# A change to a kernel

A Trainium2 kernel in raw Bass. Each change is traced through the code before it is run; then its result is given, and at the end why.

## The inputs

From the reference program:

~~~python
D_MODEL = 2048
BATCH = 1
SEQ = 256
DEPTH = 1
HG_HEADS = 8
HG_KDIM = 128
HG_VDIM = 128
HG_QF = HG_HEADS * HG_KDIM
HG_WIDTH = HG_HEADS * HG_VDIM
HG_CHUNK = 64
AT_HEADS = 16
AT_KV_HEADS = 2
AT_HEAD_DIM = 64
AT_GROUP = AT_HEADS // AT_KV_HEADS
AT_WIDTH = AT_HEADS * AT_HEAD_DIM
AT_KV_WIDTH = AT_KV_HEADS * AT_HEAD_DIM
WINDOW = 128
BLOCK = 128
D_FF = 4 * D_MODEL
EPS = 1e-6
SPLIT_SIZES = (HG_QF, HG_QF, HG_WIDTH, HG_WIDTH, AT_WIDTH, AT_KV_WIDTH, AT_KV_WIDTH, D_MODEL, D_MODEL)
D_IN = sum(SPLIT_SIZES)
N_DIFF_HEADS = 8
DIFF_QK_DIM = 64
DIFF_V_DIM = 2 * DIFF_QK_DIM
N_DSA_HEADS = 8
DSA_HEAD_DIM = 128
N_IDX_HEADS = 16
IDX_DIM = 64
INDEX_TOPK = 256
D_FF_2 = ((8 * D_MODEL // 3 + 255) // 256) * 256
ROPE_THETA = 500000.0
ROPE_FRACTION = 4
Q_BLOCK = 128
ADA_CHUNKS = 6
RMS_EPS = 1e-6
DIFF_Q = N_DIFF_HEADS * 2 * DIFF_QK_DIM
DIFF_K = N_DIFF_HEADS * 2 * DIFF_QK_DIM
DIFF_V = N_DIFF_HEADS * DIFF_V_DIM
DSA_Q = N_DSA_HEADS * DSA_HEAD_DIM
IDX_K = IDX_DIM
def setup_inputs(seed=0):
    out = dict(first_inputs(seed))
    for name, value in second_inputs(seed + 1).items():
        if name != "x":
            out[name + "_2"] = value
    return out
def setup_inputs(seed=0):
    import zlib
    import numpy as np
    out = dict(_drawn_inputs(seed))
    spreads = {}
    factors = {'q_norm': 3.48,
     'k_norm': 3.366,
     'sinks': 6.792,
     'g_attn_pre_2': 3.259,
     'g_attn_post_2': 4.676,
     'g_ffn_pre_2': 3.479,
     'g_ffn_post_2': 4.841,
     'lambda_q1_2': 64.0,
     'lambda_k1_2': 200.0,
     'lambda_q2_2': 4.103,
     'g_diff_sub_2': 5.543}
    for name, (base, spread) in spreads.items():
        noise = np.random.default_rng([zlib.crc32(name.encode()), seed]).standard_normal(out[name].shape)
        drawn = base * np.exp(spread * noise) if base else spread * noise
        out[name] = __import__('jax').numpy.asarray(drawn.astype(out[name].dtype))
    for name, factor in factors.items():
        out[name] = (out[name] * factor).astype(out[name].dtype)
    return out
~~~

## The kernel

This version passes the check below. Parts that the changes do not touch are left out, as marked.

~~~python
from contextlib import ExitStack
import numpy as np
import concourse.bass as bass
from concourse import mybir
F32 = mybir.dt.float32
F32R = mybir.dt.float32r
I32 = mybir.dt.int32
ACT = mybir.ActivationFunctionType
ALU = mybir.AluOpType
AX = mybir.AxisListType
P = 128
T = 256
D = 2048
# ... lines 14 to 19 left out
QT = (slice(0, P), slice(P, SC))
# ... lines 21 to 29 left out
    def __init__(self, before, steps, wide=None):
# ... lines 31 to 72 left out
def build(nc, x, norm_mix, w_in, lb_logits, hg_norm, q_norm, k_norm, sinks, w_hg_out, w_at_out,
# ... lines 74 to 82 left out
    with ctx:
# ... lines 84 to 95 left out
        xin = at("xin", [P, 2, D], F32, 124)
        xn = at("xn", [P, 2, D], F32, 140)
# ... lines 98 to 119 left out
        spread_in = [(at("spread_in0", [52, 1024], F32, 168), slice(0, 1024)),
                     (at("spread_in1", [52, 256], F32, 122.5), slice(1024, 1280))]
# ... lines 122 to 126 left out
        rows2 = at("rows2", [NCOL, P], F32, 203)
        dup = at("dup", [P, 2, P], F32, 202.5)
        cols = at("cols", [P, NCOL + 96], F32, 203.5)
        mod = at("mod", [P, 96], F32, 204.5)
        ada_part = at("ada_part", [P, 4, 8], F32, 204.875)
        ada_quarters = at("ada_quarters", [P, 4, 8], F32, 204.375)
        ada_turned = at("ada_turned", [P, 1024], F32, 180)
        sm_cols = at("sm_cols", [P, 256], F32, 205)
        factors = at("factors", [52, T], F32R, 206)
        lam_in = at("lam_in", [P, 4, 64], F32, 206)
        ada_ring = [ada_w[:, 0, :], ada_w[:, 1, :], ada_more[:, 0, :], ada_more[:, 1, :]]
        bada = cols[:, NCOL:NCOL + 96]
        csil = sm_cols[:, 0:16]
        lbc, omlb = sm_cols[:, 16:24], sm_cols[:, 24:32]
        eps = sm_cols[:, 32:33]
        half_pi = sm_cols[:, 33:34]
        qgain = sm_cols[:, 34:35]
        gdiff = sm_cols[:, 35:36]
        neglam = sm_cols[:, 36:37]
        lamd = sm_cols[:, 38:40]
        lame = sm_cols[:, 40:42]
# ... lines 148 to 153 stand in the diff
        gf = sm_cols[:, 112:128]
        mx = sm_cols[:, 128:144].rearrange("p (b n) -> p b n", b=2)
        nmx = sm_cols[:, 144:160].rearrange("p (b n) -> p b n", b=2)
        su = sm_cols[:, 160:176].rearrange("p (b n) -> p b n", b=2)
        es = sm_cols[:, 176:192].rearrange("p (b n) -> p b n", b=2)
        rs = sm_cols[:, 192:208].rearrange("p (b n) -> p b n", b=2)
        mx4, nmx4, su4, es4, rs4 = (sm_cols[:, c:c + 16].rearrange("p (b n) -> p b n", b=4)
                                    for c in (128, 144, 160, 176, 192))
        row_sq = [sm_cols[:, 128 + 8 * i:136 + 8 * i] for i in range(5)]
        row_sum = [sm_cols[:, 168 + 2 * i:170 + 2 * i] for i in range(5)]
        row_root = [sm_cols[:, 178 + 2 * i:180 + 2 * i] for i in range(5)]
        m8 = sm_cols[:, 208:224].rearrange("p (b n) -> p b n", b=2)
        iw = sm_cols[:, 224:256].rearrange("p (b n) -> p b n", b=2)
        cum = at("cum", [P, 8, T], F32, 96)
        ea = at("ea", [P, 4, T], F32, 104)
        eb = at("eb", [P, 4, T], F32, 108)
        ec = at("ec", [P, 4, T], F32, 112)
        ed = at("ed", [P, 4, T], F32, 116)
        hmask = at("hmask", [P, T], I32, 120)
        scan1 = at("scan1", [P, T], F32, 121)
# ... lines 174 to 181 left out
        vtd = at("vtd", [P, 2, 8, P], F32, 172)
        vts = at("vts", [P, 2, P], F32, 121)
        rl = at("rl", [P, 4, SC], F32, 112)
        sc = at("sc", [P, SC], F32, 118)
        selm = at("selm", [P, SC], F32, 119.5)
        rolled = at("rolled", [P, 4, 2, T], F32, 184)
        posi = at("posi", [P, T], I32, 180)
        ang = at("ang", [P, T], F32, 181)
        rnd = at("rnd", [P, T], F32, 182)
        red = at("red", [P, T], F32, 183)
        ps = ctx.enter_context(nc.psum_tensor("ps", [P, 8, 512], F32))
        sems = {}
        def sem(name):
            if name not in sems:
                sems[name] = ctx.enter_context(nc.semaphore(name))
            return sems[name]
        raw_loaded = [sem(f"raw_loaded{i}") for i in range(RAW_SLOTS)]
        wh_ready, wl_ready, half_used = sem("wh_ready"), sem("wl_ready"), sem("half_used")
        tile_done, half_copied, tile_summed = sem("tile_done"), sem("half_copied"), sem("tile_summed")
        ada_loaded = [sem(f"ada_loaded{i}") for i in range(4)]
# ... lines 202 to 208 stand in the diff
            return v[:, k0:k0 + (kt or v.shape[1]), :]
        win, win2 = kview(w_in), kview(w_in_2)
        G_HG, G_AT = 5376, 5376 + D
        @block.sync
        def _(sp):
            slots = raw[:].rearrange("p s (k n) -> p s k n", k=KT_PANEL)
            def load(p, slot, parts):
                sp.wait_ge(wl_ready, 2 * p + 2)
                for n, (c0, width, src) in enumerate(parts):
                    inc = 16 if n < len(parts) - 1 else PANEL_INC - 16 * n
                    sp.dma_start(slots[:, slot, :, c0:c0 + width], src).then_inc(raw_loaded[slot], inc)
# ... lines 220 to 226 stand in the diff
                sp.dma_start(dst, src).then_inc(signal, 16)
            def small_arrays():
                small(rows1[:], b_ada_2[0].rearrange("(r p) -> r p", p=P), vectors_loaded)
                for c, v in ((C_NFFN, norm_ffn), (C_GAPRE, g_attn_pre_2),
                             (C_GAPOST, g_attn_post_2), (C_GFPRE, g_ffn_pre_2), (C_GFPOST, g_ffn_post_2),
                             (C_C, c_2), (C_LB, lb_logits), (C_HG, hg_norm), (C_GD, g_diff_sub_2)):
                    r = v.rearrange("a (r p) -> (a r) p", p=P)
                    small(rows2[c:c + r.shape[0], :], r, vectors_loaded)
                for h in range(2):
                    small(rows2[C_QN:C_QN + 1, 64 * h:64 * h + 64], q_norm, vectors_loaded)
                    small(rows2[C_KN:C_KN + 1, 64 * h:64 * h + 64], k_norm, vectors_loaded)
                for i, v in enumerate((lambda_q1_2, lambda_k1_2, lambda_q2_2, lambda_k2_2)):
                    small(lam_in[:, i, :], v.to_broadcast([P, 64]))
                small(posi[:], positions_2.to_broadcast([P, T]))
                small(invf, k_invf)
                small(sink_b, sinks.to_broadcast([P, 16]))
                small(sel[:], k_sel)
                small(mask[:], k_alibi)
                small(rot[:], k_rot)
                sp.dma_start(hmask[:], k_hmask).then_inc(sem("masks_loaded"), 16)
                sp.dma_start(scan1[:], k_scan).then_inc(sem("masks_loaded"), 16)
# ... lines 248 to 316 left out
            for q in range(4):
                sp.wait_ge(sem("row_updated"), 8 + 2 * q + 1)
                sp.dma_start(out[0, 0:P, 512 * q:512 * q + 512], x_back[:, 0, 512 * q:512 * q + 512]
                             ).then_inc(sem("out_stored"), 16)
            sp.wait_ge(sem("out_stored"), 128)
# ... lines 322 to 332 left out
        ROPE_AT = dict(zip((20, 22, 28, 29, 30, 31, 36, 38, 44, 46, 51, 53, 58, 59, 66, 68, 74, 75), range(18)))
        ROLL_AT = dict(zip((18, 20, 26, 27, 28, 29, 34, 36, 42, 44, 49, 51, 56, 57, 64, 66, 72, 73), range(18)))
# ... lines 335 to 337 left out
        def half(m):
            return slice(64 * (m % 2), 64 * (m % 2) + 64)
# ... lines 340 to 342 left out
        SWA = vsems("swa")
# ... lines 344 to 358 left out
        def _(pe):
            def step(p, dp, t, dt, tiles, rhs, panels=4, split=None, after={}):
                pe.wait_ge(tile_summed, 4 * (t + dt) + 4)
                last = len(tiles) - 1
                for h in range(2 * panels):
# ... lines 364 to 381 left out
                    if h in after:
                        after[h]()
            def across(a, p, panels, b, lhs, split=None, after={}):
                last = 2 * panels - 1
                for h in range(2 * panels):
# ... lines 387 to 390 left out
                    for i in range(2):
                        sums = ps[:, b + i, :]
                        for kk in range(2):
                            k = 2 * h + kk
                            hi, lo = lhs(k, i * P), lhs(k, T + i * P)
                            w = slice(512 * kk, 512 * kk + 512)
# ... lines 397 to 402 left out
                    if h in after:
                        after[h]()
# ... lines 405 to 444 left out
                                              start=(n == ns[0] and a == 0), stop=(n == ns[-1] and a == 1))
                    mm.then_inc(sem("pair_summed"), 1)
            def pair_spreads(ns, banks, part=None):
                pe.wait_ge(sem("set_inverted"), PN_SETS.index(ns) + 1)
                for i, n in enumerate(ns):
                    if part is not None and n not in part:
                        continue
                    if i >= len(banks):
                        pe.wait_ge(sem("pair_normed"), n - len(banks) + 1)
                    for a in range(2):
                        c = P * (pair_norms[n][2] + a)
                        mm = nc.tensor.matmul(ps[:, banks[i % len(banks)], a * T:(a + 1) * T],
                                              spread[:, c:c + P], factors[:], start=True, stop=True)
                    mm.then_inc(sem("pair_spread"), 1)
            def first_turn(j):
                pe.wait_ge(sem("x_normed"), 2 * (j // 2) + 2)
                if j >= 4:
                    pe.wait_ge(sem("hs_lo"), 2 * (j - 4) + 2)
                for a in range(2):
                    for t in range(2):
# ... lines 465 to 472 stand in the diff
                nc.tensor.transpose(ps[:, 4, 0:96], rows1[:], ident[0:96, 0:96])
                nc.tensor.transpose(ps[:, 4, P:P + NCOL], rows2[:], ident[0:NCOL, 0:NCOL]
# ... lines 475 to 484 stand in the diff
            for i in range(1, 3):
                for s in range(2):
                    step(4 * s, 8 * i, s, 2 * i, FULL, from_hs)
            for s in range(6, 10):
                step(4 * s, 0, s, 0, FULL, from_hs)
            def query_sums():
                pe.wait_ge(tile_summed, 4 * 11 + 4)
                pair_sums(PN_Q, 4)
            step(40, 0, 10, 0, FULL[:2], from_hs, after={3: query_sums})
            def hg_turn(h):
                e = h % 4
                pe.wait_ge(sem("hg_prepared"), 4 * h + 4)
                if h == 0:
                    pe.wait_ge(sem("pair_normed"), 4)
                else:
                    pe.wait_ge(sem("hg_tok"), h)
                    pe.wait_ge(sem("hg_att"), h)
                for i in range(2):
                    nc.tensor.transpose(ps[:, 4, i * P:(i + 1) * P], z[:, Z_HI + h, i * P:(i + 1) * P], ident[:])
                for i in range(2):
# ... lines 505 to 644 left out
            for d in range(4):
                if d in (0, 2):
                    pe.wait_ge(tile_summed, 4 * LF1.step + 4 + 2 * d)
                across(d, L4.panel + 4 * d, 4, (4, 6, 0, 2)[d], mixed_part,
                       split=(sem("hs_lo"), ND * FILL_MIXED) if d == 0 else None,
                       after={2: out_turn_after(d - 1)} if d else {})
            def ffn_chunk(c):
                t = LF1.step + 4 * c
                for s in range(4):
# ... lines 654 to 659 left out
                    step(LF1.panel + 4 * s, 32 * c, t + s, 0, FULL, from_hs,
                         split=(sem("hs_lo"), ND * FILL_FFN) if (c, s) == (0, 0) else None,
                         after={2: out_turn_after(3), 4: factors_across} if (c, s) == (0, 0) else {})
# ... lines 663 to 794 left out
            step(L7.panel, 0, L7.step, 0, FULL, from_hs, split=(sem("hs_lo"), ND * FILL_A),
                 after={h: turn_after(0, 4 + h) for h in range(4)})
# ... lines 797 to 829 left out
            for s in range(4):
# ... lines 831 to 834 left out
                across(20 + s, L8A.panel + 2 * s, 2, 2 * (s % 2), dsa_part,
                       after={h: heads_after(88 + 4 * s + h) for h in range(4)})
# ... lines 837 to 846 left out
            for c in range(3):
# ... lines 848 to 850 left out
                for s in range(steps):
# ... lines 852 to 859 left out
                    step(up + 4 * s, 0, t + s, 0, FULL, from_hs, split=(sem("hs_lo"), ND * FILL_F) if first else None,
                         after={h: turn_after(1, 4 + h) for h in range(4)} if first else {})
# ... lines 862 to 868 left out
        def _(act):
            def feed(h, dp):
                if h >= N_HALVES:
                    return
                slot, q = (h // 2) % RAW_SLOTS, h % 2
                if q == 0:
                    act.wait_ge(raw_loaded[slot], PANEL_INC * (h // 8 + 1) + PANEL_INC // 4 * dp)
                act.wait_ge(half_used, h + 2 * dp + 1)
                nc.scalar.activation(wh[:, h % WH_SLOTS, :], raw[:, slot, HALF * q:HALF * (q + 1)], ACT.Copy
                                     ).then_inc(wh_ready, 1)
                at_half = h + 2 * dp - 4
                if at_half == 2 * LG.panel + 50:
                    act.wait_ge(sem("swa_out_lo"), 8)
                for n in ADA_LOADED.get(at_half, []):
                    ada_load(n)
                if at_half in ADA_OUT:
                    m = ADA_OUT[at_half]
                    act.wait_ge(ada_folded, m + 2)
                    act.dma_start(ada_spill[m], ada_part[:].rearrange("p i j -> p (i j)")).then_inc(ada_spilled, 16)
                if at_half in ADA_BACK:
                    m = ADA_BACK[at_half]
                    act.wait_ge(ada_spilled, 16 * (m + 1))
                    if m:
                        act.wait_ge(ada_read, m)
                    quarters = ada_spill[m].rearrange("(r c) (i j) -> c r i j", r=4, i=4)
                    for i in range(4):
                        act.dma_start(ada_quarters[32 * i:32 * i + 32, :, :], quarters[:, :, i, :]
                                      ).then_inc(ada_back, 16)
# ... lines 897 to 911 left out
            def row_squares(i, x, d, ready, n, junk=unused):
                for r in range(2):
# ... lines 914 to 916 left out
                    nc.scalar.activation(junk[:, r, :], x[:, r, 512 * d:512 * d + 512], ACT.Square,
                                         accum_out=row_sq[i][:, 4 * r + d:4 * r + d + 1]
# ... lines 919 to 929 left out
            def last_steps():
                for d in range(4):
                    p = L4.panel + 4 * d
                    for h in range(8):
                        feed(2 * p + h + 4, 0)
# ... lines 935 to 950 left out
                    else:
                        act.wait_ge(half_used, 2 * p_end + 4)
                    nc.scalar.activation(dst[:, r, 512 * d:512 * d + 512], ps[:, b + r, :], ACT.Copy
                                         ).then_inc(across_copied, 1)
            def pair_squares(ns):
                for n in ns:
                    if n >= 2:
                        act.wait_ge(sem("pair_summed"), n - 1)
                    t0 = pair_norms[n][0]
                    nc.scalar.activation(psq[:, n % 2, :, :], z[:, t0:t0 + 2, :], ACT.Square
                                         ).then_inc(sem("pair_squared"), 1)
            def pair_roots(ns, b):
                act.wait_ge(sem("pair_summed"), ns[-1] + 1)
                if ns[0]:
                    act.wait_ge(sem("pair_spread"), ns[0])
                nc.scalar.activation(rstd[0:20, 1, :], ps[0:20, b, 0:T], ACT.Sqrt, bias=eps[0:20, :],
                                     scale=1.0 / 64).then_inc(sem("set_rooted"), 1)
            act.dma_start(ident[:], k_ident).then_inc(sem("ident_loaded"), 16)
            act.dma_start(rows2[C_NMIX:C_NMIX + ND, :], norm_mix.rearrange("a (r p) -> (a r) p", p=P)
                          ).then_inc(sem("ident_loaded"), 16)
# ... lines 971 to 983 stand in the diff
                for a in range(2):
                    k = 2 * j + a
# ... lines 986 to 994 stand in the diff
                nc.scalar.activation(lbc, lbc, ACT.Exp).then_inc(sem("setup_funcs"), 1)
                nc.scalar.activation(lame, lamd, ACT.Exp).then_inc(sem("setup_funcs"), 1)
            def trig_table(w):
                act.wait_ge(sem("angle_ready"), w + 1)
                nc.scalar.activation(trig[:, w, 1, :], red[:], ACT.Sin).then_inc(sem("trig_made"), 1)
                nc.scalar.activation(trig[:, w, 0, :], red[:], ACT.Abs).then_inc(sem("trig_made"), 1)
                act.wait_ge(sem("trig_made"), 3 * w + 2)
                nc.scalar.activation(trig[:, w, 0, :], trig[:, w, 0, :], ACT.Sin, bias=half_pi, scale=-1.0
                                     ).then_inc(sem("trig_made"), 1)
# ... lines 1004 to 1011 stand in the diff
                                             ).then_inc(sem("cols_ready"), 1)
                        nc.scalar.activation(bada, ps[:, 4, 0:96], ACT.Copy).then_inc(sem("cols_ready"), 1)
                        act.dma_start(dup[:], k_dup).then_inc(sem("masks_loaded"), 16)
                    if (s, h) == (1, 1):
                        setup_funcs()
                    if s == 1 and h in (3, 7):
                        trig_table(h // 4)
                copy_halves(s, 0, 4 * s + 4, 0)
            def two_steps(lay, i):
                for s in range(2):
                    p, t = lay.panel + 4 * s, lay.step + s
                    for h in range(8):
                        feed(2 * p + h + 4, 8 * i)
                    copy_halves(t, 2 * i, p + 4, 8 * i)
            for i in range(1, 3):
                two_steps(L1, i)
            def hg_exps(lo, n, shifted):
                b = slice(lo % 4, lo % 4 + n)
                act.wait_ge(sem("hg_shifted"), shifted)
                nc.scalar.activation(eb[:, b, :], ea[:, b, :], ACT.Exp, scale=-1.0).then_inc(sem("hg_exp"), 1)
# ... lines 1032 to 1037 left out
            for s in range(6, 11):
                for h in range(8):
                    if (s, h) == (10, 7):
                        copy_halves(10, 0, 44, 0, widths=(P, P))
                    feed(8 * s + h + 4, 0)
# ... lines 1043 to 1081 left out
            def swa_exps(u):
                act.wait_ge(SWA["maxed"], u + 1)
                for j in range(2):
                    for qt in range(2):
                        p = smw1[:, u % 4, j, QT[qt]]
                        i = 2 * j + qt
                        nc.scalar.activation(p, p, ACT.Exp, bias=nmx4[:, u % 4, i:i + 1],
                                             accum_out=su4[:, u % 4, i:i + 1]).then_inc(SWA["expd"], 1)
# ... lines 1090 to 1145 left out
            for s in range(8):
                for h in range(8):
                    if h == 7:
                        gates_out(s)
                    feed(2 * (LG.panel + 4 * s) + h + 4, 0)
# ... lines 1151 to 1153 left out
            def outputs(s):
                p, t = LY.panel + 2 * s, LY.step + s
                for h in range(4):
                    feed(2 * p + h + 4, 0)
# ... lines 1158 to 1172 left out
            def hidden(c):
                for s in range(4):
                    p, t = LF1.panel + 4 * s, LF1.step + 4 * c + s
                    for h in range(8):
                        feed(2 * p + h + 4, 32 * c)
# ... lines 1178 to 1198 left out
            def down(c):
                for d in range(4):
                    p = LF1.panel + 16 + 4 * d
                    for h in range(8):
                        feed(2 * p + h + 4, 32 * c)
# ... lines 1204 to 1237 left out
            def exps(v, u):
                act.wait_ge(v["maxed"], u + 1)
                for j in range(2):
                    for qt in range(2):
                        p = smw1[:, u % 4, j, QT[qt]]
                        i = 2 * j + qt
                        nc.scalar.activation(p, p, ACT.Exp, bias=nmx4[:, u % 4, i:i + 1],
                                             accum_out=su4[:, u % 4, i:i + 1]).then_inc(v["expd"], 1)
# ... lines 1246 to 1339 left out
            for s in range(3):
                for h in range(8):
                    feed(2 * (L7.panel + 4 * s) + h + 4, 0)
# ... lines 1343 to 1352 left out
            for i in range(8):
                p = L7N.panel + 4 * i
                for h in range(8):
                    if h == 7:
                        narrow_out(i)
                    feed(2 * p + h + 4, 0)
                    heads_of_second(2 * (p - L7.panel) + h)
            for s in range(4):
                p = L8A.panel + 2 * s
                for h in range(4):
                    feed(2 * p + h + 4, 0)
# ... lines 1364 to 1367 left out
            for s in range(4):
                p = L8B.panel + 2 * s
                for h in range(4):
                    feed(2 * p + h + 4, 0)
# ... lines 1372 to 1380 left out
            def gated(p, t, u):
                for h in range(8):
                    feed(2 * p + h + 4, 0)
# ... lines 1384 to 1392 left out
            for c in range(2):
                for s in range(8):
                    gated(LF2.panel + 48 * c + 4 * s, LF2.step + 8 * c + s, (16 * c, 2 * s))
                for d in range(4):
                    p = LF2.panel + 48 * c + 32 + 4 * d
                    for h in range(8):
                        feed(2 * p + h + 4, 0)
# ... lines 1400 to 1412 left out
            for d in range(4):
                p = LF2.panel + 120 + 3 * d
                for h in range(6):
                    feed(2 * p + h + 4, 0)
# ... lines 1417 to 1425 left out
        def _(dve):
# ... lines 1427 to 1432 left out
            def feed(h, dp):
                if h >= N_HALVES:
                    return
                slot, q = (h // 2) % RAW_SLOTS, h % 2
                dve.wait_ge(wh_ready, h + 2 * dp + 1)
                nc.vector.tensor_tensor(wl[:, h % WH_SLOTS, :], raw[:, slot, HALF * q:HALF * (q + 1)],
                                        wh[:, h % WH_SLOTS, :], ALU.subtract).then_inc(wl_ready, 1)
                at_half = h + 2 * dp - 4
                if at_half in ADA_FOLDED:
                    ada_fold(ADA_FOLDED[at_half])
                if at_half in ADA_CLOSED:
                    ada_close(ADA_CLOSED[at_half])
                if at_half in ADA_ADDED:
                    ada_add(ADA_ADDED[at_half] // 16, ADA_ADDED[at_half] % 16)
            def ada_add(chunk, k):
# ... lines 1448 to 1451 left out
                else:
                    dve.wait_ge(ada_used, 16 * chunk + k + 4)
                    ins = nc.vector.scalar_tensor_tensor(out=ada_acc[:], in0=ada_ring[k % 4], scalar=csil[:, k:k + 1],
                                                         in1=ada_acc[:], op0=ALU.mult, op1=ALU.add)
                ins.then_inc(ada_used, 1)
            def ada_fold(chunk):
# ... lines 1458 to 1461 left out
                nc.vector.tensor_reduce(ada_part[:].rearrange("p i j -> p j i"),
                                        ada_turned[:].rearrange("p (j i c) -> p j i c", i=4, c=32), AX.X, ALU.add
                                        ).then_inc(ada_folded, 1)
            def ada_close(chunk):
                dve.wait_ge(ada_back, 64 * (chunk + 1))
                sums = mod[:, 8 * chunk:8 * chunk + 8]
                link(nc.vector.tensor_reduce(sums, ada_quarters[:].rearrange("p r j -> p j r"), AX.X, ALU.add))
                nc.vector.tensor_tensor(sums, sums, bada[:, 8 * chunk:8 * chunk + 8], ALU.add).then_inc(ada_read, 1)
            def total(t, dt, n, dst, m=P, inc=1):
                dve.wait_ge(half_copied, 4 * (t + dt) + n + 1)
                nc.vector.tensor_tensor(dst, ps[0:m, bank(t, n), 0:T], te[0:m, n, :], ALU.add
# ... lines 1473 to 1482 left out
            def last_steps():
                for d in range(4):
                    for h in range(8):
                        feed(2 * L4.panel + 8 * d + h + 4, 0)
# ... lines 1487 to 1496 left out
            def rows_add(a, p_end, b, dst, src, d):
                for r in range(2):
# ... lines 1499 to 1502 left out
                    c = slice(512 * d, 512 * d + 512)
                    nc.vector.tensor_tensor(dst[:, r, c], src[:, r, c], ps[:, b + r, :], ALU.add
                                            ).then_inc(across_summed, 1)
            def rows_gain(i, y, row, d, r):
                dve.wait_ge(sem("row_squared"), 8 * i + 2 * d + r + 1)
                c = slice(512 * d, 512 * d + 512)
                nc.vector.tensor_tensor(y[:, r, c], y[:, r, c], row[:, c], ALU.mult).then_inc(sem("row_gained"), 1)
            def rows_root(i):
                dve.wait_ge(sem("row_squared"), 8 * i + 8)
                nc.vector.tensor_reduce(row_sum[i], row_sq[i].rearrange("p (r d) -> p r d", r=2), AX.X, ALU.add
# ... lines 1513 to 1516 left out
            def rows_normed(f, q):
                i, src, dst, _, _, _ = FILLS[f]
                c = slice(512 * q, 512 * q + 512)
# ... lines 1520 to 1522 left out
            def rows_value(f, j):
                _, _, _, gain, shift, fill = FILLS[f]
                dve.wait_ge(sem("rows_turned"), 8 * f + j + 9)
                for k in (2 * j, 2 * j + 1):
                    if k >= 4:
                        dve.wait_ge(sem("hs_lo"), ND * fill + k - 3)
                    nc.vector.tensor_scalar(ts[:, k % 4, :], ps[:, 4 * f + j % 4, (k % 2) * T:(k % 2 + 1) * T],
                                            gain[:, k:k + 1], shift[:, k:k + 1], ALU.mult, ALU.add
# ... lines 1531 to 1549 left out
            def pair_invert(ns):
                dve.wait_ge(sem("set_rooted"), PN_SETS.index(ns) + 1)
                link(nc.vector.reciprocal(rstd[0:20, 1, :], rstd[0:20, 1, :]))
                link(nc.vector.tensor_copy(factors[0:20, :], rstd[0:20, 1, :]))
                nc.vector.tensor_tensor(factors[32:52, :], rstd[0:20, 1, :], factors[0:20, :], ALU.subtract
                                        ).then_inc(sem("set_inverted"), 1)
            def pair_scale(ns, banks, part=None):
                for i, n in enumerate(ns):
                    if part is not None and n not in part:
                        continue
                    t0, _, _, gain = pair_norms[n]
                    dve.wait_ge(sem("pair_spread"), n + 1)
                    nc.vector.scalar_tensor_tensor(out=z[:, t0:t0 + 2, :], in0=z[:, t0:t0 + 2, :], scalar=gain,
                                                   in1=ps[:, banks[i % len(banks)], :].rearrange(
                                                       "p (a t) -> p a t", a=2),
                                                   op0=ALU.mult, op1=ALU.mult).then_inc(sem("pair_normed"), 1)
            nc.vector.memset(ones[:], 1.0).then_inc(sem("consts_set"), 1)
            nc.vector.memset(eps, EPS).then_inc(sem("consts_set"), 1)
            nc.vector.memset(half_pi, float(np.pi / 2)).then_inc(sem("consts_set"), 1)
            nc.vector.memset(m8[:, 0, 0:2], 0.0).then_inc(wl_ready, 2 * RAW_SLOTS)
            nc.vector.memset(m8[:, 0, 2:4], 0.0).then_inc(half_used, WH_SLOTS)
# ... lines 1571 to 1576 stand in the diff
                c = slice(512 * q, 512 * q + 512)
                for t in range(2):
                    nc.vector.tensor_scalar(xn[:, t, c], xin[:, t, c], x_root[:, t:t + 1], None, ALU.mult
                                            ).then_inc(sem("x_normed"), 1)
            def first_low(j):
                dve.wait_ge(sem("hs_hi"), 2 * j + 2)
                for a in range(2):
                    k = 2 * j + a
                    nc.vector.scalar_tensor_tensor(out=hs[:, k, T:2 * T], in0=ps[:, 4 + j % 4, a * T:(a + 1) * T],
# ... lines 1586 to 1599 stand in the diff
                dve.wait_ge(sem("cols_ready"), 3)
                link(nc.vector.tensor_tensor(lbc, cols[:, C_LB:C_LB + 8], cols[:, C_LB:C_LB + 8], ALU.subtract))
                link(nc.vector.tensor_tensor(lam_in[:, 0, :], lam_in[:, 0, :], lam_in[:, 1, :], ALU.mult))
                link(nc.vector.tensor_tensor(lam_in[:, 1, :], lam_in[:, 2, :], lam_in[:, 3, :], ALU.mult))
                link(nc.vector.tensor_reduce(lamd, lam_in[:, 0:2, :], AX.X, ALU.add))
                link(nc.vector.tensor_scalar(gdiff, feat(C_GD), 1.0 - lam_init, None, ALU.mult))
                nc.vector.tensor_scalar(qgain, feat(C_QN), 0.125, None, ALU.mult).then_inc(sem("setup_values"), 1)
            def setup_second():
                dve.wait_ge(sem("setup_funcs"), 3)
                link(nc.vector.reciprocal(omlb, lbc))
                link(nc.vector.tensor_tensor(lbc, lbc, omlb, ALU.mult))
                link(nc.vector.tensor_tensor(lbc, lbc, lbc, ALU.subtract))
                link(nc.vector.tensor_scalar(omlb, lbc, -1.0, 1.0, ALU.mult, ALU.add))
                link(nc.vector.tensor_tensor(neglam, lame[:, 1:2], lame[:, 0:1], ALU.subtract))
                link(nc.vector.tensor_scalar(neglam, neglam, -lam_init, None, ALU.add))
            two_pi = 2 * np.pi
            parts = []
            rest = two_pi
            for bits in (9, 11, 24):
                e = 2.0 ** (np.floor(np.log2(rest)) - bits + 1)
                parts.append(float(np.float32(np.floor(rest / e) * e)))
                rest -= parts[-1]
            magic = 1.5 * 2.0 ** 23
            def angles(w):
                if w:
                    dve.wait_ge(sem("angle_ready"), 1)
                link(nc.vector.tensor_copy(ang[:], posi[:]))
                link(nc.vector.tensor_scalar(ang[:], ang[:], invf[:, w:w + 1], None, ALU.mult))
                link(nc.vector.tensor_scalar(rnd[:], ang[:], float(1 / two_pi), magic, ALU.mult, ALU.add))
                link(nc.vector.tensor_scalar(rnd[:], rnd[:], -magic, None, ALU.add))
                for c in parts:
                    link(nc.vector.scalar_tensor_tensor(out=ang[:], in0=rnd[:], scalar=-c, in1=ang[:],
                                                        op0=ALU.mult, op1=ALU.add))
                if w:
                    dve.wait_ge(sem("trig_made"), 3)
                nc.vector.tensor_scalar(red[:], ang[:], 3.1415925, -3.1415925, ALU.min, ALU.max
                                        ).then_inc(sem("angle_ready"), 1)
            def to_z(i, s, t):
                for n in range(4):
                    total(t, 2 * i, n, z[:, 8 * i + 4 * s + n, :])
# ... lines 1640 to 1647 stand in the diff
                        setup_second()
                    if s == 1 and h in (1, 5):
                        angles(h // 4)
                to_z(0, s, s)
            def two_steps(lay, i, finish):
                for s in range(2):
                    p, t = lay.panel + 4 * s, lay.step + s
                    for h in range(8):
                        feed(2 * p + h + 4, 8 * i)
                    finish(i, s, t)
            for i in range(1, 3):
                two_steps(L1, i, to_z)
            def chunked(a):
                return a.rearrange("p h (c t) -> p (h c) t", t=64)
            def hg_shift(lo, n):
                b = slice(lo % 4, lo % 4 + n)
                cb = chunked(cum[:, lo:lo + n, :])
                for dst, at_ in ((ea, 31), (ed, 63)):
                    nc.vector.tensor_tensor(chunked(dst[:, b, :]), cb,
                                            cb[:, :, at_:at_ + 1].to_broadcast([P, 4 * n, 64]),
                                            ALU.subtract).then_inc(sem("hg_shifted"), 1)
            def hg_decay(lo, n, exps):
                b = slice(lo % 4, lo % 4 + n)
# ... lines 1671 to 1679 left out
            for s in range(6, 11):
                for h in range(8):
# ... lines 1682 to 1684 left out
                    feed(8 * s + h + 4, 0)
                    if (s, h) == (6, 3):
                        dve.wait_ge(sem("hg_func"), 1)
                        for j in range(8):
                            f = z[:, Z_HF + j, :]
                            nc.vector.tensor_scalar(f, f, omlb[:, j:j + 1], lbc[:, j:j + 1], ALU.mult, ALU.add
                                                    ).then_inc(sem("hg_forget"), 1)
                    if (s, h) == (7, 2):
                        dve.wait_ge(sem("hg_func"), 3)
                        k8 = z[:, Z_HF:Z_HF + 8, :]
                        nc.vector.tensor_scalar(k8, k8, -1.0, 1.0, ALU.mult, ALU.add).then_inc(sem("hg_key"), 1)
                        dve.wait_ge(sem("masks_loaded"), 48)
                    if s == 7 and h in (3, 4, 5, 6):
                        for j in (2 * h - 6, 2 * h - 5):
                            nc.vector.tensor_tensor_scan(cum[:, j, :], scan1[:], cum[:, j, :], 0.0, ALU.mult, ALU.add
# ... lines 1700 to 1720 left out
            def hg_advance(h):
                dve.wait_ge(sem("hg_kv"), 2 * h + 2)
                for c in range(3):
# ... lines 1724 to 1726 left out
                    else:
                        dve.wait_ge(sem("hg_state"), 3 * h + c)
                        ins = nc.vector.scalar_tensor_tensor(
                            out=st[:, h % 2, c, :], in0=st[:, h % 2, c - 1, :],
                            scalar=dl[:, h % 4, c:c + 1], in1=kv, op0=ALU.mult, op1=ALU.add)
# ... lines 1732 to 1735 left out
            def swa_mask(u):
# ... lines 1737 to 1740 left out
                for j, m in enumerate(heads):
                    dve.wait_ge(SWA["scored"], 2 * u + j + 1)
                    slope = float(np.float32(2.0) ** np.float32(-8.0 * (4 * g + m + 1) / 16))
                    nc.vector.scalar_tensor_tensor(out=smw1[:, b, j, :], in0=mask[:], scalar=-slope,
                                                   in1=ps[:, 4 + j, 0:SC], op0=ALU.mult, op1=ALU.add
# ... lines 1746 to 1748 left out
                for qt in range(2):
                    nc.vector.tensor_reduce(m3[:, :, qt], smw1[:, b, :, QT[qt]], AX.X, ALU.max
# ... lines 1751 to 1756 left out
            def swa_weigh(u):
                b = u % 4
                dve.wait_ge(SWA["expd"], 5 * (u + 1))
                link(nc.vector.tensor_tensor(su4[:, b, :], su4[:, b, :], es4[:, b, :], ALU.add))
# ... lines 1761 to 1816 left out
            for n in range(GATE_HALVES):
                feed(2 * LG.panel + n + 4, 0)
                heads_of_first(n)
            def outputs(s):
                p, t = LY.panel + 2 * s, LY.step + s
                for h in range(4):
                    feed(2 * p + h + 4, 0)
# ... lines 1824 to 1832 left out
                for n in range(2):
                    dve.wait_ge(sem("gated"), 4 * s + n + 3)
                    nc.vector.tensor_tensor(z[:, 2 * s + n + Z_MIX, :], ts[:, n, :], ts[:, 2 + n, :],
                                            ALU.add).then_inc(sem("mixture"), 1)
# ... lines 1837 to 1845 left out
            def ffn_up(c):
                for s in range(4):
                    p, t = LF1.panel + 4 * s, LF1.step + 4 * c + s
                    u = 4 * s
                    for h in range(8):
                        feed(2 * p + h + 4, 32 * c)
# ... lines 1852 to 1875 left out
            def ffn_down(c):
                for d in range(4):
                    p = LF1.panel + 32 * c + 16 + 4 * d
                    for h in range(8):
                        feed(2 * p + h + 4, 0)
# ... lines 1881 to 1884 left out
            def modulate(dst, m0, c0, one):
                link(nc.vector.scalar_tensor_tensor(out=dst, in0=mod[:, m0:m0 + ND], scalar=one,
                                                    in1=cols[:, c0:c0 + ND], op0=ALU.add, op1=ALU.mult))
# ... lines 1888 to 1903 left out
            def rope_add(r):
                t0, n, _ = ropes[r]
                dve.wait_ge(sem("rope_cos"), r + 1)
                nc.vector.tensor_tensor(z[:, t0:t0 + n, :], z[:, t0:t0 + n, :], ts[:, 2 * (r % 2):2 * (r % 2) + n, :],
                                        ALU.add).then_inc(sem("rope_done"), 1)
            def index_add(i):
                dve.wait_ge(sem("idx_relu"), i + 1)
                for qt in range(2):
                    if i:
                        dve.wait_ge(sem("idx_added"), 2 * i + qt - 1)
                    nc.vector.scalar_tensor_tensor(out=sc[:, QT[qt]], in0=rl[:, i % 4, QT[qt]],
                                                   scalar=iw[:, qt, i:i + 1], in1=sc[:, QT[qt]],
                                                   op0=ALU.mult, op1=ALU.add).then_inc(sem("idx_added"), 1)
# ... lines 1917 to 1931 left out
            def select():
                dve.wait_ge(picked, TOPK // 2)
                link(nc.vector.tensor_scalar(sc[:], sc[:], TAKEN / 1.5, -NEG, ALU.is_le, ALU.mult))
                link(nc.vector.scalar_tensor_tensor(out=selm[:], in0=sc[:], scalar=NEG, in1=mask[:],
                                                    op0=ALU.add, op1=ALU.add))
            def mask_and_max(v, u, scale, add):
                b = u % 4
                for j in range(2):
                    dve.wait_ge(v["scored"], 2 * u + j + 1)
                    nc.vector.scalar_tensor_tensor(out=smw1[:, b, j, :], in0=ps[:, 4 + j, 0:SC], scalar=scale,
                                                   in1=add[:], op0=ALU.mult, op1=ALU.add).then_inc(v["masked"], 1)
                dve.wait_ge(v["masked"], 2 * u + 2)
                m3 = mx4[:, b, :].rearrange("p (m a) -> p m a", a=2)
                for qt in range(2):
                    nc.vector.tensor_reduce(m3[:, :, qt], smw1[:, b, :, QT[qt]], AX.X, ALU.max
# ... lines 1947 to 1964 left out
            def diff_weigh(u):
# ... lines 1966 to 1973 left out
                for qt in range(2):
                    p1, p2 = smw1[:, b, 0, QT[qt]], smw1[:, b, 1, QT[qt]]
                    dve.wait_ge(DIFF["weighted"], 4 * u + qt + 1)
                    nc.vector.scalar_tensor_tensor(out=p1, in0=p1, scalar=rs4[:, b, qt:qt + 1], in1=p2,
                                                   op0=ALU.mult, op1=ALU.add).then_inc(DIFF["weighted"], 1)
# ... lines 1979 to 2021 left out
            for s in range(3):
                for h in range(8):
                    feed(2 * (L7.panel + 4 * s) + h + 4, 0)
# ... lines 2025 to 2033 left out
            for n in range(24, 104):
                feed(2 * L7.panel + n + 4, 0)
                heads_of_second(n)
            for s in range(4):
                p = L8B.panel + 2 * s
                for h in range(4):
                    feed(2 * p + h + 4, 0)
# ... lines 2041 to 2051 left out
            for d in range(4):
                c = slice(512 * d, 512 * d + 512)
                dve.wait_ge(sem("row_gained"), 2 * d + 2)
                for r in range(2):
                    nc.vector.scalar_tensor_tensor(out=x_back[:, r, c], in0=mix_rows[:, r, c],
                                                   scalar=row_root[R_MIXED][:, r:r + 1], in1=x_back[:, r, c],
                                                   op0=ALU.mult, op1=ALU.add).then_inc(sem("row_updated"), 1)
            rows_root(R_F)
            rows_fill(1)
            def gated(p, t, u):
                for h in range(8):
                    feed(2 * p + h + 4, 0)
# ... lines 2064 to 2076 left out
            for c in range(2):
                for s in range(8):
                    gated(LF2.panel + 48 * c + 4 * s, LF2.step + 8 * c + s, (16 * c, 2 * s))
                for d in range(4):
                    p = LF2.panel + 48 * c + 32 + 4 * d
                    for h in range(8):
                        feed(2 * p + h + 4, 0)
# ... lines 2084 to 2092 left out
            for d in range(4):
                p = LF2.panel + 120 + 3 * d
                for h in range(6):
                    feed(2 * p + h + 4, 0)
# ... lines 2097 to 2105 left out
            for d in range(4):
                c = slice(512 * d, 512 * d + 512)
                dve.wait_ge(sem("row_gained"), 8 + 2 * d + 2)
                for r in range(2):
                    nc.vector.scalar_tensor_tensor(out=x_back[:, r, c], in0=ff_rows[:, r, c],
                                                   scalar=row_root[R_FF][:, r:r + 1], in1=x_back[:, r, c],
                                                   op0=ALU.mult, op1=ALU.add).then_inc(sem("row_updated"), 1)
    return nc
def constants():
# ... lines 2115 to 2136 left out
    return dict(
# ... lines 2138 to 2161 left out
~~~

## The check

Each version is built for the chip and then run in the instruction-level simulator with its race detector on. The run must end, and the outputs must be finite and agree with the reference within bounds. A version can fail by a data race, a semaphore race, a deadlock, NaN or inf, wrong values, a read of memory that it has not written, or a refusal by the build. The simulator fills memory that was never written with NaN and refuses most reads of bytes that still belong to an earlier tile.

## Change 1, to the kernel above

~~~diff
--- before.py
+++ after.py
@@ -148,6 +148,7 @@
         invf = sm_cols[:, 42:44]
         sink_b = sm_cols[:, 44:60]
         x_sum, x_root = sm_cols[:, 60:62], sm_cols[:, 62:64]
+        x_part = sm_cols[:, 128:132]
         a1 = sm_cols[:, 64:80]
         ga = sm_cols[:, 80:96]
         a2 = sm_cols[:, 96:112]
@@ -202,7 +203,7 @@
         across_done, across_copied, across_summed = sem("across_done"), sem("across_copied"), sem("across_summed")
         ada_used, ada_folded, ada_read = sem("ada_used"), sem("ada_folded"), sem("ada_read")
         ada_spilled, ada_back = sem("ada_spilled"), sem("ada_back")
-        vectors_loaded, small_loaded, x_loaded = sem("vectors_loaded"), sem("small_loaded"), [sem("x_loaded0"), sem("x_loaded1")]
+        vectors_loaded, small_loaded, x_loaded = sem("vectors_loaded"), sem("small_loaded"), [sem(f"x_loaded{i}") for i in range(4)]
         block = ctx.enter_context(nc.Block())
         def kview(w, k0=0, kt=None):
             v = w[0].rearrange("(k p) n -> p k n", p=P)
@@ -220,7 +221,9 @@
             def ks(v, k):
                 return v[:, KT_PANEL * k:KT_PANEL * (k + 1)]
             for t in range(2):
-                sp.dma_start(xin[:, t, :], x[0, t * P:(t + 1) * P, :]).then_inc(x_loaded[t], 16)
+                for q in range(2):
+                    sp.dma_start(xin[:, t, 1024 * q:1024 * q + 1024], x[0, t * P:(t + 1) * P, 1024 * q:1024 * q + 1024]
+                                 ).then_inc(x_loaded[2 * t + q], 16)
             loads = {vectors_loaded: 0, small_loaded: 0}
             def small(dst, src, signal=small_loaded):
                 loads[signal] += 1
@@ -465,8 +468,11 @@
                         mm = nc.tensor.transpose(ps[:, 4 + j % 4, a * T + t * P:a * T + (t + 1) * P],
                                                  xn[:, t, (2 * j + a) * P:(2 * j + a + 1) * P], ident[:])
                 mm.then_inc(sem("xn_turned"), 1)
-            def first_turn_after(j):
-                return lambda: first_turn(j)
+            def first_turns_after(*pairs):
+                def turn():
+                    for j in pairs:
+                        first_turn(j)
+                return turn
             def vectors_turn():
                 pe.wait_ge(vectors_loaded, 16 * N_VECTORS)
                 pe.wait_ge(sem("hs_lo"), 10)
@@ -475,10 +481,11 @@
                                     ).then_inc(sem("vectors_turned"), 1)
             pe.wait_ge(sem("ident_loaded"), 32)
             nc.tensor.transpose(ps[:, 3, 0:ND], rows2[0:ND, :], ident[0:ND, 0:ND]).then_inc(sem("vectors_turned"), 1)
-            for j in range(4):
-                first_turn(j)
+            first_turn(0)
+            first_turn(1)
             step(0, 0, 0, 0, FULL, from_hs, split=(sem("hs_lo"), 0),
-                 after=dict([(h, first_turn_after(4 + h)) for h in range(4)] + [(5, vectors_turn)]))
+                 after={0: first_turns_after(2, 3), 1: first_turns_after(4), 2: first_turns_after(5), 3: first_turns_after(6),
+                        4: first_turns_after(7), 5: vectors_turn})
             pe.wait_ge(sem("hs_lo"), ND)
             pe.wait_ge(sem("cols_ready"), 3)
             step(4, 0, 1, 0, FULL, from_hs)
@@ -971,13 +978,15 @@
             act.wait_ge(sem("consts_set"), 3)
             nc.scalar.activation(m8[:, 1, 4:5], eps, ACT.Sqrt)
             for t in range(2):
-                act.wait_ge(x_loaded[t], 16)
-                nc.scalar.activation(xn[:, t, :], xin[:, t, :], ACT.Square, accum_out=x_sum[:, t:t + 1]
-                                     ).then_inc(sem("x_squared"), 1)
+                for q in range(2):
+                    act.wait_ge(x_loaded[2 * t + q], 16)
+                    c = slice(1024 * q, 1024 * q + 1024)
+                    nc.scalar.activation(xn[:, t, c], xin[:, t, c], ACT.Square, accum_out=x_part[:, 2 * t + q:2 * t + q + 1]
+                                         ).then_inc(sem("x_squared"), 1)
                 if t == 0:
                     act.wait_ge(sem("vectors_turned"), 1)
                     nc.scalar.activation(cols[:, 0:ND], ps[:, 3, 0:ND], ACT.Copy).then_inc(sem("cols_ready"), 1)
-            act.wait_ge(sem("x_squared"), 2)
+            act.wait_ge(sem("x_reduced"), 1)
             nc.scalar.activation(x_root, x_sum, ACT.Sqrt, bias=eps, scale=1.0 / D).then_inc(sem("x_rooted"), 1)
             def first_high(j):
                 act.wait_ge(sem("xn_turned"), j + 1)
@@ -986,9 +995,13 @@
                     nc.scalar.activation(hs[:, k, 0:T], ps[:, 4 + j % 4, a * T:(a + 1) * T], ACT.Copy,
                                          scale=cols[:, C_NMIX + k:C_NMIX + k + 1]).then_inc(sem("hs_hi"), 1)
             act.wait_ge(sem("cols_ready"), 1)
-            for h in range(4):
+            for h in range(2):
                 feed(h, 0)
                 first_high(h)
+            feed(2, 0)
+            feed(3, 0)
+            first_high(2)
+            first_high(3)
             def setup_funcs():
                 act.wait_ge(sem("setup_values"), 1)
                 nc.scalar.activation(csil, cols[:, C_C:C_C + ND], ACT.Silu).then_inc(sem("setup_funcs"), 1)
@@ -1004,8 +1017,8 @@
             for s in range(2):
                 for h in range(8):
                     feed(8 * s + h + 4, 0)
-                    if s == 0 and h < 4:
-                        first_high(4 + h)
+                    if s == 0 and 1 <= h < 5:
+                        first_high(3 + h)
                     if (s, h) == (0, 6):
                         act.wait_ge(sem("vectors_turned"), 2)
                         nc.scalar.activation(cols[:, ND:NCOL], ps[:, 4, P + ND:P + NCOL], ACT.Copy
@@ -1571,6 +1584,9 @@
             nc.vector.memset(m8[:, 0, 4:6], 0.0).then_inc(tile_summed, 8)
             nc.vector.memset(m8[:, 0, 6:8], 0.0).then_inc(ada_used, 4)
             nc.vector.memset(m8[:, 1, 0:2], 0.0).then_inc(ada_folded, 1)
+            dve.wait_ge(sem("x_squared"), 4)
+            nc.vector.tensor_reduce(x_sum, x_part.rearrange("p (t q) -> p t q", t=2), AX.X, ALU.add
+                                    ).then_inc(sem("x_reduced"), 1)
             dve.wait_ge(sem("x_rooted"), 1)
             link(nc.vector.reciprocal(x_root, x_root))
             def first_normed(q):
@@ -1586,14 +1602,17 @@
                                                    scalar=cols[:, C_NMIX + k:C_NMIX + k + 1], in1=hs[:, k, 0:T],
                                                    op0=ALU.mult, op1=ALU.subtract).then_inc(sem("hs_lo"), 1)
             first_normed(0)
+            feed(0, 0)
+            first_low(0)
             first_normed(1)
-            for h in range(4):
-                feed(h, 0)
-                if h == 2:
-                    first_normed(2)
-                if h == 3:
-                    first_normed(3)
-                first_low(h)
+            feed(1, 0)
+            first_low(1)
+            first_normed(2)
+            feed(2, 0)
+            first_low(2)
+            first_normed(3)
+            feed(3, 0)
+            first_low(3)
             lam_init = 0.8 - 0.6 * float(np.exp(-0.3 * 0))
             def setup_first():
                 dve.wait_ge(small_loaded, 16 * N_SMALL)
@@ -1640,8 +1659,8 @@
             for s in range(2):
                 for h in range(8):
                     feed(8 * s + h + 4, 0)
-                    if s == 0 and h < 4:
-                        first_low(4 + h)
+                    if s == 0 and 1 <= h < 5:
+                        first_low(3 + h)
                     if (s, h) == (1, 0):
                         setup_first()
                     if (s, h) == (1, 2):
~~~

### Trace

1. The hunks, in diff order:
   - `x_part = sm_cols[:, 128:132]` is a new name over existing bytes.
   - `x_loaded` grows from two to four semaphores.
   - SP loads `xin` in four DMAs of [128, 1024], index `2 * t + q`.
   - PE: `first_turns_after(*pairs)` replaces `first_turn_after`. Pairs 0 and 1 are turned before `step(0, ...)`, pairs 2 and 3 after half 0, and pairs 4, 5, 6, 7 after halves 1, 2, 3, 4. `vectors_turn` stays after half 5. PSUM banks 4 to 7 are used.
   - ACT: four squares accumulate into `x_part`. The wait before the root becomes `x_reduced`.
   - ACT: the order becomes feed 0, high 0, feed 1, high 1, feed 2, feed 3, high 2, high 3. In the loop, high(3+h) follows for h = 1..4.
   - DVE: a new `tensor_reduce` fills `x_sum`. Norms are interleaved with feeds and lows, and low(3+h) comes in the loop.

2. Do the loads cover `xin`? For t=0,q=0 the columns are 0:1024 with signal 0. For t=1,q=1 they are 1024:2048 with signal 3. Each semaphore has one DMA of 16, and ACT waits `x_loaded[2 * t + q]` for 16 before reading the same `c`. The Trainium skill's DMA page says that only the full 16 means the data has landed, and that one semaphore per in-flight buffer is right. That holds here. Waits on `x_loaded` in left-out lines are not visible.

3. Who writes `x_part` before it is read? The columns `2 * t + q` are 0, 1, 2, 3, all written by `accum_out`. Does the accumulator need a zeroed target? The old code used `accum_out=x_sum[:, t:t + 1]` with no printed memset of that column, and no printed instruction adds to it, so it is an output that gets overwritten. DVE waits `x_squared` 4. ACT makes four increments in order, so all four columns are complete.

4. Do bytes 128:132 collide with another user? `mx`, `mx4` and `row_sq[0]` start there. `m8` is at 208:224, so the startup memsets miss it. The printed users of `mx4` and `row_sq` follow scores and row squares, which come long after `x_rooted`, and the root itself waits for the reduce. No overlap in time appears.

5. Is the reduce legal? The input [128, 2, 2] is reduced over X to [128, 2], which is t by q summed over q. All of it is F32 in SBUF. It gives the sum of squares of each row over 2048 columns, and the scale `1.0 / D` is unchanged. ACT waits `x_reduced` 1 before `activation(x_root, x_sum, ...)`, a cross-engine edge on the producing instruction.

6. The old `act.wait_ge(sem("x_squared"), 2)` is gone. Did it protect `xn`, where the squares put their junk? `first_normed` rewrites `xn` on DVE. DVE has itself waited `x_squared` 4, so every junk write is complete, and the `xin` loads are behind those squares. ACT reading `x_sum` is reached through `x_reduced`. The edge is replaced.

7. Can the startup cycle? DVE waits for the squares. Between the squares of t=0 and t=1, ACT waits `vectors_turned` 1, which PE gives after `ident_loaded` 32, from DMAs that ACT issued earlier. ACT also waits `consts_set` 3, which DVE increments before its new wait. The loads on SP stand ahead of the panel loads. Nothing waits backwards.

8. First trip of the new order:
   - DVE does norm 0 (`x_normed` 2). PE turn 0 and turn 1 both need `2 * (j // 2) + 2` = 2, so they proceed.
   - ACT feed 0 needs `half_used` 1, and the DVE memset gives WH_SLOTS. High 0 needs `xn_turned` 1.
   - DVE feed 0 needs `wh_ready` 1, and low 0 needs `hs_hi` 2. Then `hs_lo` is 2.
   - PE half 0 uses k 0 and 1, which is pair 0. The split waits themselves are in left-out lines; with one pair per half the need is `hs_lo` 2.

9. Second trip. After half 0, PE runs turn 2 and turn 3, needing `x_normed` 4. DVE issues norm 1 after low 0 and before feed 1, so no loop closes. High 1 needs `xn_turned` 2, already issued before half 0. ACT then runs feeds 2 and 3. Their `half_used` needs are 3 and 4, met by the initial count if WH_SLOTS is 4. That value is in a left-out line. High 2 then needs `xn_turned` 3, which needs only half 0. High 3 needs 4.

10. DVE norm 2, feed 2 (`wh_ready` 3, issued by ACT before high 2), low 2 (`hs_hi` 6), norm 3, feed 3, low 3. PE half 1 needs low 1. Turn 4 after half 1 needs `x_normed` 6 and `hs_lo` 2. Norm 2 depends on nothing from PE beyond low 1, so it comes.

11. Middle trip. ACT feed 4 needs `half_used` 5, which is half 0 used. Feed 5 needs half 1. High 4 needs `xn_turned` 5, given after half 1. DVE feed 5 and low 4 follow, giving `hs_lo` 10, and PE half 4 can run. PE halves 2 and 3 need only lows 2 and 3. Turn 5 after half 2 needs `hs_lo` 4. Turn 6 after half 3 needs `x_normed` 8, from norm 3, which precedes low 3.

12. Last trip. ACT feed 8 needs `half_used` 9, half 4 done. High 7 needs `xn_turned` 8, given after half 4, and half 4 needs low 4, which is older. DVE then gives low 7 after feed 8. Half 7 needs it, and ACT does not need half 7 first. Low 5 and low 6 follow feeds 6 and 7, which need halves 2 and 3, before halves 5 and 6. Each feed index occurs once on both engines, in the old order.

13. PSUM reuse. Turns 2 and 3 write banks 6 and 7 for the first time, beside step 0. Could step 0 own them? In the old code turns 6 and 7 wrote banks 6 and 7 after halves 2 and 3 of the same step, with that step's sums open, so its sums lie elsewhere. Turns 4 to 7 wait `hs_lo` 2, 4, 6, 8, each after both ACT and DVE read the bank, since `first_low` waits for the high. `vectors_turn` rewrites bank 4 under `hs_lo` 10, past low 4. ACT reads it at (0, 6), after feed 10 needs half 6. Step 1 keeps its `hs_lo` ND and `cols_ready` 3 waits.

14. Bank 3 holds the gain transpose. ACT copies it out before its first `first_high`, and half 0 waits behind low 0. That is the same protection as before.

15. Does anything reuse `xn` (140 to 156 KiB) that relied on turn 7 coming after half 3? Turn 7 is now after half 4, one half later. The addresses of `ada_w` and the spread loads are partly left out. The printed `spread_in0` at 168 and `spread_in1` at 122.5 (1 KiB) miss both `xn` and `xin` (124 to 140). The rest cannot be settled here.

16. Weighing. No fault was found in the printed lines. The riskiest new access is DVE's read of `x_part`, closed by `dve.wait_ge(sem("x_squared"), 4)`. The riskiest schedule point is turns 2 and 3 after half 0, closed by norm 1 preceding feed 1. A small residue lies in unseen reuse of `xn` and in three more semaphores. The forecast is that the version should pass.

Verdict before the run: it passes the check (chance of passing: 87 in 100).

### Result

The version passed the check. It also gave the right result on a Trainium2 chip.

## Why change 1 passed

A near version failed with a semaphore race:

~~~text
SemaphoreRace: Activation (I-16694) waits for semaphore $124 x_loaded0 >= 16, which can be met by SP (I-127) (incremented it to 16) and also by SP (I-128) (incremented it to 32): on hardware the wait may pass after either.
~~~

From that version to this one:

~~~diff
--- before.py
+++ after.py
@@ -204,5 +204,5 @@
         ada_used, ada_folded, ada_read = sem("ada_used"), sem("ada_folded"), sem("ada_read")
         ada_spilled, ada_back = sem("ada_spilled"), sem("ada_back")
-        vectors_loaded, small_loaded, x_loaded = sem("vectors_loaded"), sem("small_loaded"), [sem("x_loaded0"), sem("x_loaded1")]
+        vectors_loaded, small_loaded, x_loaded = sem("vectors_loaded"), sem("small_loaded"), [sem(f"x_loaded{i}") for i in range(4)]
         block = ctx.enter_context(nc.Block())
         def kview(w, k0=0, kt=None):
@@ -224,5 +224,5 @@
                 for q in range(2):
                     sp.dma_start(xin[:, t, 1024 * q:1024 * q + 1024], x[0, t * P:(t + 1) * P, 1024 * q:1024 * q + 1024]
-                                 ).then_inc(x_loaded[t], 16)
+                                 ).then_inc(x_loaded[2 * t + q], 16)
             loads = {vectors_loaded: 0, small_loaded: 0}
             def small(dst, src, signal=small_loaded):
@@ -980,5 +980,5 @@
             for t in range(2):
                 for q in range(2):
-                    act.wait_ge(x_loaded[t], 16 * q + 16)
+                    act.wait_ge(x_loaded[2 * t + q], 16)
                     c = slice(1024 * q, 1024 * q + 1024)
                     nc.scalar.activation(xn[:, t, c], xin[:, t, c], ACT.Square, accum_out=x_part[:, 2 * t + q:2 * t + q + 1]
~~~

The easiest place to break was the arrival of the quarter loads. SP now issues two DMAs for each `t`, and ACT squares each half as soon as it lands. Each DMA has its own semaphore: `.then_inc(x_loaded[2 * t + q], 16)` is met by `act.wait_ge(x_loaded[2 * t + q], 16)`, so one increment of 16 answers one wait.

The near version kept two semaphores and waited `16 * q + 16`. Its message names I-127, which brings `x_loaded0` to 16, and I-128, which brings it to 32, as both able to meet ACT's wait for 16. The DMA page gives the rule: engine completions of a later DMA can fill the count of an earlier one still in flight, so each in-flight slot needs its own semaphore.

The rest of the chain is ordered too. DVE reads `x_part` only after `dve.wait_ge(sem("x_squared"), 4)`, and ACT takes the root only after `act.wait_ge(sem("x_reduced"), 1)`. The late turns find their norms: turns 2 and 3 need `x_normed` 4, and `first_normed(1)` stands before `feed(1, 0)` and waits for nothing from half 0. Turns 4 to 7 reuse a bank only after `hs_lo` 2, 4, 6 and 8.

The trace in hindsight. Step 2 decided it: one DMA of 16 per semaphore, the very point on which the near version failed.

Step 9 is false in "which needs only half 0": turn 2 also waits for `x_normed` 4. Step 11 is false in "PE halves 2 and 3 need only lows 2 and 3": half 2 also stands behind turn 4, which waits for `x_normed` 6, and half 3 behind turn 5, which waits for `x_normed` 6 and `hs_lo` 4. Neither closes a cycle.

Steps 8, 9 and 11 rested on left-out split waits and `WH_SLOTS`; steps 2 and 15 left unseen waits and uses of `xn` open. The result settles these for the simulator, and the separate chip run gave the right result.

To carry over. When one load is split into several DMAs in flight, check that each has its own semaphore wherever a wait is meant for one part alone; a threshold on a shared semaphore below the total of all the DMAs in flight on it does not tell which DMA landed.
